# A change to a kernel

A Trainium2 kernel in Tile. Each change is traced through the code before it is run; then its result is given, and at the end why.

## The inputs

From the reference program:

~~~python
D_MODEL = 1024
BATCH = 1
SEQ = 1024
DEPTH = 2
N_HEADS = 16
N_KV_HEADS = 4
HEAD_DIM = 64
GROUP = N_HEADS // N_KV_HEADS
ATTN_WIDTH = N_HEADS * HEAD_DIM
KV_WIDTH = N_KV_HEADS * HEAD_DIM
WINDOW = 128
BLOCK = 128
ATTN_IN = 2 * ATTN_WIDTH + 2 * KV_WIDTH
POOL_WIDTH = D_MODEL
POOL_WINDOWS = (2, 4, 8, 16)
N_POOL_GROUPS = len(POOL_WINDOWS)
POOL_GC = POOL_WIDTH // N_POOL_GROUPS
POOL_IN = 2 * POOL_WIDTH
N_MIXERS = 2
N_A = (DEPTH + 1) // 2
N_B = DEPTH // 2
EPS = 1e-6
DEPTH_2 = 1
GRID_W = 64
N_META = 16
NA_HEADS = 8
NA_HEAD_DIM = 64
NA_WIDTH = NA_HEADS * NA_HEAD_DIM
NA_WIN_H = 8
NA_WIN_W = 16
HG_HEADS = 4
HG_DK = 128
HG_DV = 128
HG_KDIM = HG_HEADS * HG_DK
HG_VDIM = HG_HEADS * HG_DV
HG_CHUNK = 16
D_FF = 4 * D_MODEL
IN_SPLIT = (NA_WIDTH, NA_WIDTH, NA_WIDTH,
            HG_KDIM, HG_KDIM, HG_KDIM, HG_VDIM, HG_VDIM,
            D_MODEL, D_MODEL)
IN_COLS = sum(IN_SPLIT)
_drawn_inputs = setup_inputs
def setup_inputs(seed=0):
    out = dict(first_inputs(seed))
    for name, value in second_inputs(seed + 1).items():
        if name != "x":
            out[name + "_2"] = value
    return out
def setup_inputs(seed=0):
    import zlib
    import numpy as np
    out = dict(_drawn_inputs(seed))
    spreads = {}
    factors = {'attn_sinks': 8.0, 'hg_norm_2': 3.246, 'na_rpb_2': 8.0, 'hg_lb_logits_2': 3.477}
    for name, (base, spread) in spreads.items():
        noise = np.random.default_rng([zlib.crc32(name.encode()), seed]).standard_normal(out[name].shape)
        drawn = base * np.exp(spread * noise) if base else spread * noise
        out[name] = __import__('jax').numpy.asarray(drawn.astype(out[name].dtype))
    for name, factor in factors.items():
        out[name] = (out[name] * factor).astype(out[name].dtype)
    return out
~~~

## The kernel

This version passes the check below. Parts that the changes do not touch are left out, as marked.

~~~python
import itertools
from contextlib import ExitStack
import concourse.bass as bass
import concourse.tile as tile
from concourse import mybir
from concourse.masks import make_identity
from concourse._compat import with_exitstack
F32 = mybir.dt.float32
F32R = mybir.dt.float32r
BF16 = mybir.dt.bfloat16
U8 = mybir.dt.uint8
I32 = mybir.dt.int32
# ... lines 13 to 15 left out
PSUM = bass.MemoryType.PSUM
P = 128
T = 1024
D = 1024
NT = T // P
KT = D // P
NM = 16
# ... lines 23 to 25 left out
def fused_kernel(tc, a, out, stop=None, dbg=None):
    nc = tc.nc
    ctx = ExitStack()
    def f(x):
        return x.bitcast(F32)
    def dump(name, ap):
        if dbg is not None and name in dbg:
            nc.sync.dma_start(out=dbg[name], in_=ap)
    const = ctx.enter_context(tc.tile_pool(name="const", bufs=1))
    small = ctx.enter_context(tc.tile_pool(name="small", bufs=6))
    wpool = ctx.enter_context(tc.tile_pool(name="wpool", bufs=3))
# ... lines 37 to 42 left out
    def load_w(*parts):
        raw = wpool.tile([P, 1024], F32, name="wraw", bufs=3)
        for view, src in parts:
            nc.sync.dma_start(out=view(raw), in_=src)
        return raw
    def split_w(view, shape, cut=1):
        n = 1
        for s in shape:
            n *= s
        hi = wpool.tile([P, 1024], F32R, name="whi")
        lo = wpool.tile([P, 1024], F32R, name="wlo")
        hv, lv = hi[:, :n], lo[:, :n]
        if len(shape) == 2:
            hv = hv.rearrange("p (a b) -> p a b", a=shape[0])
            lv = lv.rearrange("p (a b) -> p a b", a=shape[0])
        elif len(shape) == 3:
            hv = hv.rearrange("p (a b c) -> p a b c", a=shape[0], b=shape[1])
            lv = lv.rearrange("p (a b c) -> p a b c", a=shape[0], b=shape[1])
        n = shape[0] // cut
        for i in range(0, shape[0], n):
            nc.scalar.copy(out=hv[:, i:i + n], in_=view[:, i:i + n])
            nc.gpsimd.tensor_tensor(out=lv[:, i:i + n], in0=view[:, i:i + n], in1=f(hv[:, i:i + n]), op=ALU.subtract)
        return hv, lv
    def cols(w, c0):
        return (lambda r: r.rearrange("p (k c) -> p k c", k=KT), w[:, c0:c0 + P].rearrange("(k p) c -> p k c", p=P))
    def w_cols(w, c0):
        raw = load_w(cols(w, c0))
        return split_w(raw.rearrange("p (k c) -> p k c", k=KT), [KT, P])
    def w_rows(w, r0, nk, c0, nc_):
        per = 1024 // nc_
        outs = []
        for i in range(0, nk, per):
            n = min(per, nk - i)
            ra = r0 + i * P
            raw = load_w((lambda r: r[:, :n * nc_].rearrange("p (k c) -> p k c", k=n),
                          w[ra:ra + n * P, c0:c0 + nc_].rearrange("(k p) c -> p k c", p=P)))
            h, l = split_w(raw[:, :n * nc_].rearrange("p (k c) -> p k c", k=n), [n, nc_])
            outs += [(h[:, j, :], l[:, j, :]) for j in range(n)]
        return outs
    def mm3(ps, terms, first=True, last=True, chain=False):
# ... lines 83 to 91 left out
    def split_evac(hi, lo, src, lo_eng=None):
        nc.scalar.copy(out=hi, in_=src)
        return (lo_eng or nc.vector).tensor_tensor(out=lo, in0=src, in1=f(hi), op=ALU.subtract)
    def newton(hv, rv, wv, out=None):
# ... lines 96 to 105 left out
    def small3(c):
        return [small.tile([P, c], F32, name=f"{v}{c}", bufs=6 if c in (1, 4) else 1) for v in ("hx", "r", "w")]
    def rsqrt(ss, n, rows=P):
        hx, r, w_ = small3(ss.shape[-1])
        nc.vector.tensor_scalar(out=hx[:rows], in0=ss[:rows], scalar1=0.5 / n, scalar2=0.5 * EPS, op0=ALU.mult,
                                op1=ALU.add)
        newton(hx[:rows], r[:rows], w_[:rows])
        return r
    def rnorm(src, n, pool, tag="junk", rows=P, **kw):
        junk = pool.tile([P, 1024], BF16, name=tag, **kw)
        ss = small.tile([P, 1], F32, name="ss")
        nc.scalar.activation(out=junk[:rows, :src.shape[-1]], in_=src, func=AF.Square, accum_out=ss[:rows])
        return rsqrt(ss, n, rows)
    class XT:
# ... lines 120 to 122 left out
        def at(self, k, sl):
            i = int(sl.start >= self.cut)
            assert i or sl.stop <= self.cut
            if i not in self.h:
                self.h[i] = xt.tile([P, KT, 512 if i else 528], F32R, name=f"xh{i}")
                self.l[i] = xt.tile([P, KT, 512 if i else 528], F32R, name=f"xl{i}")
            v = slice(sl.start - i * self.cut, sl.stop - i * self.cut)
            return self.h[i][:, k, v], self.l[i][:, k, v]
    def transposed(alloc, xn, gcol, xx, t0, off=0):
# ... lines 132 to 144 left out
    def pieces_fm(ps_pool, xx, w, evac, cs=slice(0, T), cut=1):
        got, kn = [], KT // cut
        def one(sl, i):
# ... lines 148 to 150 left out
            if i == 0:
                got[1:] = [ps_pool.tile([P, 512], F32, name="mm")]
            v = got[1][:, :sl.stop - sl.start]
            mm3(v, [((w_[0][:, k, :], w_[1][:, k, :]), xx.at(k, sl))
                    for k in range(i * kn, (i + 1) * kn)], i == 0, i == cut - 1)
            if i == cut - 1:
                evac(v, sl)
        return [lambda sl=sl, i=i: one(sl, i) for sl in spans(cs) for i in range(cut)]
    def proj_fm(ps_pool, w, xx, evac, cs=slice(0, T)):
        run(pieces_fm(ps_pool, xx, lambda: w, evac, cs))
    def run(calls):
        for c_ in calls:
            c_()
    H0, H1, LO, HI = slice(0, 512), slice(512, T), slice(0, 4), slice(4, 8)
    added, loads, made = [None], [None], [None]
    def bank():
# ... lines 167 to 180 stand in the diff
    def split_into(t_, parts):
        for i in range(2):
            made[:] = [split_evac(t_[:, 2 * i:2 * i + 2, :], t_[:, 4 + 2 * i:6 + 2 * i, :], parts[i])]
        return t_
    def split_b(b_):
        res = []
        for i in range(2):
            hi, lo = [wpool.tile([P, 1024], F32R, name=n).rearrange("p (k c) -> p k c", k=2) for n in ("whi", "wlo")]
            split_evac(hi, lo, b_[i], nc.gpsimd)
            res.append((hi, lo))
        return res
    def times(banks, s_, w_, first, by_t=False, rows=range(4)):
        for i, t in [(i, t) for t in rows for i in range(2)] if by_t else [(i, t) for i in range(2) for t in rows]:
# ... lines 194 to 198 left out
    def in_two(t_):
        return [t_[:, 2 * i:2 * i + 2, :] for i in range(2)]
    def split_a(tag, parts):
        return split_into(xt.tile([P, KT, 512], F32R, name=tag), parts)
    def split_group(view, n):
        hv, lv = [wpool.tile([P, 1024], F32R, name=m)[:, :n * P].rearrange("p (k c) -> p k c", k=n)
                  for m in ("whi", "wlo")]
        nc.scalar.copy(out=hv, in_=view)
# ... lines 207 to 209 left out
        ps = bank()
# ... lines 211 to 213 left out
    class Rows:
        def __init__(self, tiles, ss, junk):
            self.x, self.ss, self.junk = tiles, ss, junk
        def at(self, t, ch):
            return self.x[t][:, ch * 512:ch * 512 + 512]
        def squares(self, t, ch):
            i = 4 * ch + t % 4
            nc.scalar.activation(out=self.junk()[:, :512], in_=self.at(t, ch), func=AF.Square,
                                 accum_out=self.ss[t // 4][:, i:i + 1])
        def scale(self, t0, n, r):
            for j in range(n):
                for m, csl in enumerate((slice(0, 512), slice(512, D)) if n == 1 else (slice(0, D),)):
                    x_ = self.x[t0 + j][:, csl]
                    if (j + m) % 2:
                        a_ = nc.scalar.activation(out=x_, in_=x_, func=AF.Copy, scale=r[:, j:j + 1])
                    else:
                        v_ = nc.vector.tensor_scalar_mul(x_, x_, r[:, j:j + 1])
            return a_.ins, v_.ins
        def norms(self, t0, n):
            i, ss = t0 % 4, self.ss[t0 // 4]
            vec(ss[:, i:i + n], ss[:, i:i + n], ss[:, 4 + i:4 + i + n], ALU.add)
            return self.scale(t0, n, rsqrt(ss[:, i:i + n], D))
    def turn_half(xx, rows, gcol, k, a11=None, off=0, na=4):
        ps = turned(rows[:4], k)
        h, l = xx.at(k, slice(off, off + 512))
        nc.scalar.activation(out=h, in_=ps, func=AF.Copy, scale=gcol[:, k:k + 1])
        nc.vector.scalar_tensor_tensor(out=l, in0=ps, scalar=gcol[:, k:k + 1], in1=f(h), op0=ALU.mult,
# ... lines 241 to 254 stand in the diff
            act[f"S{i}"] = lambda k, i=i: (sh[i][0][:, k, :], sh[i][1][:, k, :])
        def product(ps, s_, w_, first):
            mm3(ps, [((w_[0][:, k, :], w_[1][:, k, :]), act[s_](k)) for k in range(4)], first, True, chain=True)
        def first_two(p, w_):
            b_, a_ = bank(), bank()
            product(b_, "A11", [v[:, LO, :] for v in w_], True)
            c_ = res.copy(p, "11", b_)
            product(a_, "A12", [v[:, HI, :] for v in w_], True)
            res.add(p, "11", c_, a_)
            return b_
        def raw():
            return wpool.tile([P, 1024], F32, name="wraw", bufs=3).rearrange("p (k c) -> p k c", k=KT)
        def load_raw(p, i):
            if p >= npr:
                return None
            r_ = raw_tile() if p else raw()
            loads[:] = [nc.sync.dma_start(out=r_, in_=cols(w, col(p, i))[1])]
            return r_
        def weight_sums(r1, r2, tt):
            vec(r2[:, LO], r2[:, LO], r2[:, HI], ALU.subtract)
# ... lines 275 to 282 stand in the diff
            ga, gb = gcol[:, j:j + 1], gcol[:, 4 + j:5 + j]
            s3, a21, s2 = stage(), stage(), stage()
            def fused(out_, ps, g_, y_, op):
                nc.vector.scalar_tensor_tensor(out=out_, in0=ps, scalar=g_, in1=y_, op0=ALU.mult, op1=op)
            fused(s3, pa, ga, a11(j), ALU.subtract)
            nc.scalar.activation(out=a21, in_=pa, func=AF.Copy, scale=ga)
            fused(s2, pb, gb, s3, ALU.add)
            split_evac(sh[2][0][:, j, :], sh[2][1][:, j, :], s2)
            fused(a21, pb, gb, a21, ALU.add)
            split_evac(*xx.at(j, H1), a21)
# ... lines 293 to 305 stand in the diff
                banks[j + 1] = [turned(rows[4:], j + 1 + k) for k in (0, 4)]
# ... lines 307 to 312 stand in the diff
            open_[p] = first_two(p, wf[p])
        opened()
        def pair(p, r1, r2, tt=None):
            if p:
                tt = raw()
                if p not in open_:
                    open_[p] = first_two(p, split_group(r1, KT))
                with tc.issue_after(ready.pop(p)):
                    done = weight_sums(r1, r2, tt)
                if p + 1 < NF:
                    ready[p + 1] = done
            res.opened(p)
            b_, c_ = open_.pop(p), bank()
            g = split_group(tt, KT)
            product(b_, "S2", [v[:, LO] for v in g], False)
            c12 = res.copy(p, "12", b_)
            product(c_, "S1", [v[:, HI] for v in g], True)
# ... lines 330 to 344 left out
        for p in range(npr):
            res.start(p)
            rs[p + 2] = pair(p, *rs.pop(p))
    x = a["x"][0]
    lay = ExitStack()
    otp = lay.enter_context(tc.tile_pool(name="otp", bufs=1))
    ot = otp.tile([P, KT, T], F32, name="ot")
    for t in range(NT):
        nc.sync.dma_start(out=ot[:, t, :], in_=x[t * P:(t + 1) * P, :])
        if t == 3:
            wk0 = load_w(cols(a["attn_w_in"][0], 1024))
            wk1 = load_w(cols(a["attn_w_in"][0], 1024 + P))
    vecs = const.tile([P, 56], F32, name="vecs")
    g_attn, g_pool, c_scale = vecs[:, 0:8], vecs[:, 8:16], vecs[:, 16:24]
    g_mix, g_mlp = vecs[:, 24:32], vecs[:, 32:40]
    rfin = const.tile([P, NT], F32, name="rfin")
    lb = const.tile([P, 2, 2, 4], F32, name="lb")
    lm = const.tile([P, 2, 4], F32, name="lm")
    w_in, w_out = a["attn_w_in"][0], a["attn_w_out"][0]
    w_pin, w_mix, w_pout = a["pool_w_in"][0], a["pool_w_mix"][0], a["pool_w_out"][0]
    dram = ctx.enter_context(tc.tile_pool(name="dram", bufs=1, space=bass.MemoryType.DRAM))
    d_x1 = dram.tile([NT, P, D], F32, name="d_x1")
    d_m = {n: dram.tile([P, 4, 512], F32, name=f"d_m{n}") for n in ("A11", "A12", "A22", "S1", "S2", "S3", "S4")}
    def split_ot(cs, hfs, eng):
        for c in cs:
            for hf in hfs:
                sl = slice(hf * 512, hf * 512 + 512)
                split_evac(*oo.at(c, sl), ot[:, c, sl], eng)
    def out_weights(kp, ch):
        parts = []
        for k in range(2):
            c = kp * 2 + k
            for j in range(2):
                r0 = (8 * (c // 4) + 4 * j + c % 4) * 64
                parts.append((lambda r, j=j, k=k: r[64 * j:64 * j + 64, k * 512:(k + 1) * 512],
                              w_out[r0:r0 + 64, ch * 512:ch * 512 + 512]))
        raw = load_w(*parts)
        h, l = split_w(raw.rearrange("p (k c) -> p k c", k=2), [2, 512])
        return [(h[:, k, :], l[:, k, :]) for k in range(2)]
    def out_piece(ps_pool, kp, ws, dst, t):
        ps = ps_pool.tile([P, 512], F32, name="mm")
# ... lines 386 to 388 left out
    with lay:
        with ExitStack() as ph:
            kv = ph.enter_context(tc.tile_pool(name="kv", bufs=1))
            qp = ph.enter_context(tc.tile_pool(name="qp", bufs=2))
            sp = ph.enter_context(tc.tile_pool(name="sp", bufs=3))
            SB = 3
            psm = ph.enter_context(tc.tile_pool(name="psm", bufs=6 - SB, space=PSUM))
            psa = ph.enter_context(tc.tile_pool(name="psa", bufs=2, space=PSUM))
            rows = f(qp.tile([P, T], F32R, name="q4", bufs=4)[:64, :P])
            sink = kv.tile([P, 16], F32, name="sink")
            nc.scalar.dma_start(out=rows[:8, :], in_=a["norm_g"][0].rearrange("(k p) -> k p", p=P))
            r0 = 8
# ... lines 401 to 415 left out
            xx = XT()
            def w_pair(base, c):
                c0 = base + (c // 4) * 512 + (c % 4) * 64
                src = w_in.rearrange("(k p) c -> p k c", p=P)
                raw = load_w(*[(lambda r, j=j: r.rearrange("p (k j c) -> p k j c", k=KT, j=2)[:, :, j, :],
                                src[:, :, c0 + j * 256:c0 + j * 256 + 64]) for j in range(2)])
                return split_w(raw.rearrange("p (k c) -> p k c", k=KT), [KT, P])
            qs = {}
# ... lines 424 to 431 left out
            def squares(t0, n):
                ssq = small.tile([P, n], F32, name="nm" if n == 2 else "ss4")
                for i in range(n):
                    junk = sp.tile([P, 1024], BF16, name="s")
# ... lines 436 to 468 left out
            lv = vecs[:, 40:56].rearrange("p (a l h) -> p a l h", a=2, l=2)
# ... lines 470 to 491 left out
            def scores(c, b):
# ... lines 493 to 504 left out
                for n in range(3):
                    for j in range(2):
                        rows = slice(64 * j, 64 * j + 64)
# ... lines 508 to 526 left out
                ph_ = sp.tile([P, 2, 2, P], F32R, name="ph", bufs=2)
# ... lines 528 to 530 left out
            def values(c, b, pt):
# ... lines 532 to 537 left out
                for j in range(2):
                    rows = slice(64 * j, 64 * j + 64)
# ... lines 540 to 543 left out
            fill, ss, tm_ = {}, {}, {}
# ... lines 545 to 573 left out
        xp = ExitStack()
        ctx.callback(xp.close)
        ur = xp.enter_context(tc.tile_pool(name="ur", bufs=1, side="right"))
        psm = xp.enter_context(tc.tile_pool(name="psm", bufs=8, space=PSUM))
        def u_tile(dt=F32):
            return ur.tile([P, 16 + T], dt, name="u", bufs=3)
        def s_tile(dt=F32):
            return ur.tile([P, 16 + T], dt, name="sum", bufs=3)
        def z_tile():
            return ur.tile([P, T], F32, name="z", bufs=2)
        def raw_tile():
            return ur.tile([P, KT, P], F32, name="raw", bufs=4)
        ea = ur.tile([P, 3, 512], F32, name="ea")
        X = Rows([z_tile() for _ in range(2)] + [u_tile()[:, :T] for _ in range(2)]
                 + [raw_tile().rearrange("p k c -> p (k c)") for _ in range(4)],
                 [ur.tile([P, 8], F32, name=f"nss{h}") for h in range(2)], lambda: ea[:, 0, :])
        fa = [s_tile() for _ in range(2)]
        def a11(j):
# ... lines 592 to 601 left out
        for kp in range(2):
            for ch in range(2):
                ws = out_weights(kp, ch) if ch else ws0[kp]
                for t in range(0 if ch else 4, NT):
                    out_piece(psm, kp, ws, X.at(t, ch), t)
        xx = XT()
        for h in range(2):
            for ch in range(2):
                ws = out_weights(2, ch)
                for t in range(4 * h, 4 * h + 4):
                    out_piece(psm, 2, ws, X.at(t, ch), t)
            ws = [out_weights(3, ch) for ch in range(2)]
            if h:
                with tc.issue_after(scaled[0]):
                    wu0 = w_cols(w_pin, 0)
            for i in range(4):
                t = 4 * h + i
                for ch in range(2):
                    out_piece(psm, 3, ws[ch], X.at(t, ch), t)
                    X.squares(t, ch)
                nc.sync.dma_start(out=d_x1[t], in_=X.x[t])
                if t == 3:
                    scaled = X.norms(0, 4)
                if t == 6:
                    X.norms(4, 3)
                for k in ((0, 1, 2), (3, 4, 5), (6, 7), ())[i] if h else ():
                    turn_half(xx, X.x, g_pool, k, a11)
        scaled = X.norms(7, 1)
    if stop == "attn":
        ctx.close()
        return
    w2 = a["w_in_2"][0]
    d_h = dram.tile([NT, P, D], F32, name="d_h")
    d_na = dram.tile([4, P, T], F32, name="d_na")
    d_hg = dram.tile([4, P, T], F32, name="d_hg")
    d_y = dram.tile([8, P, T], F32, name="d_y")
    d_gate = dram.tile([16, P, T], F32, name="d_gate")
# ... lines 639 to 652 stand in the diff
                       allow_small_or_imprecise_dtypes=True)
        for g in range(4):
            nc.gpsimd.tensor_scalar_min(cnt[:, g, :], cnt[:, g, :], float(2 << g))
        rp = pn.tile([P, 127], F32, name="rp")
        nc.gpsimd.memset(rp, 0.0)
        nc.gpsimd.dma_start(out=rp[:120, 48:79], in_=a["na_rpb_2"][0].rearrange("h r c -> (h r) c"))
        slots, sts, EARLY = [], itertools.count(), (2, 3, 4)
        def stage():
            if not slots:
                slots.extend(t_[:, n:n + 512] for t_ in (u_tile(), u_tile(), z_tile(), s_tile()) for n in (0, 512))
            return slots[next(sts) % 8]
        def opened():
# ... lines 665 to 670 left out
        class Pooled:
            def __init__(self):
                self.t, self.pp, self.todo = {}, {}, []
            def steps(self, n=2):
                for c_ in self.todo[:n]:
                    c_()
                del self.todo[:n]
            def dst(self, p, key):
                j, sl = int(key[1]) - 1, slice(int(key[0]) * 512 - 512, int(key[0]) * 512)
                if (p, j) not in self.t:
                    self.t[p, j] = z_tile() if p % 2 else u_tile()
                    if p % 2 == 0:
                        nc.gpsimd.memset(self.t[p, j][:, :16], 0.0)
                t_ = self.t[p, j]
                return t_[:, sl] if p % 2 else t_[:, 16 + sl.start:16 + sl.stop]
            def start(self, p):
# ... lines 687 to 693 stand in the diff
            def copy(self, p, key, ps):
                if key != "11":
                    self.steps(1)
                c_ = ea[:, p - 2, :] if p in EARLY and key == "11" else self.dst(p, key)
                nc.scalar.copy(out=c_, in_=ps)
                return c_
            def add(self, p, key, c_, ps):
                added[:] = [vec(c_, c_, ps, ALU.add)]
                if p % 2 and (p, key) != (3, "11"):
                    nc.scalar.activation(out=c_, in_=c_, func=AF.Silu)
                if key != "11":
                    self.steps()
# ... lines 706 to 712 stand in the diff
                    c_ = self.dst(p, "11")
                    nc.scalar.activation(out=c_, in_=ea[:, p - 2, :], func=AF.Silu if p % 2 else AF.Copy)
                if p % 2:
                    self.steps(len(self.todo))
                else:
# ... lines 718 to 725 stand in the diff
                    vec(nxt[:, lo:], cur[-1][:, lo:], cur[-1][:, lo - step:16 + T - step], ALU.add)
                    cur.append(nxt)
                def less_u():
                    pr, c_ = u[:, 16:], cur[-1]
                    first = small.tile([P, 16], F32, name="first", bufs=2)
                    vec(first, c_[:, 16:32], cnt[:, g, :], ALU.mult)
                    vec(pr[:, :16], first, u[:, 16:32], ALU.subtract)
# ... lines 733 to 746 stand in the diff
                mm3(ps, [((wm[k][0][:, j * P:(j + 1) * P], wm[k][1][:, j * P:(j + 1) * P]),
# ... lines 748 to 798 stand in the diff
        load_x(1, 1)
        load_x(1, 0)
        nc.gpsimd.dma_start(out=fg, in_=a["final_g"].partition_broadcast(P))
        x2 = XT(NM)
        nc.gpsimd.dma_start(out=mt[:NM], in_=a["meta_tokens_2"])
        def square(t, ch, i):
            c = 4 * ch + t % 4
            nc.scalar.activation(out=junk, in_=X.at(t, ch), func=AF.Square, accum_out=ss[t // 4][i][:, c:c + 1])
        def add_p(banks, h, ch, done=False, rows=range(4)):
            for i in rows:
                t = 4 * h + i
                dst = X.at(t, ch)
                vec(dst, dst, banks[i], ALU.add)
# ... lines 812 to 817 left out
        def second_norms(t0, n):
# ... lines 819 to 821 left out
            hx, r_, w_ = small3(2 * n)
# ... lines 823 to 840 left out
        ops = split_b(w21)
# ... lines 842 to 845 left out
        times(A_, oa[1], ops, True)
        with tc.issue_after(made[0].ins):
            less(w11, w11, w12)
        ops = o6, split_b(w11)
        o5 = split_a("xh0", in_two(ring["S1"]))
        load_m("S3")
        less(w21, w21, w11)
        less(w11, w22, w11)
        add_p(A_, 0, 0, True)
        times(B, *ops, False)
        ops = o5, split_b(w11)
        o4 = split_a("xh1", in_two(ring["A22"]))
        add_p(B, 0, 1)
        C = banks4()
# ... lines 860 to 866 stand in the diff
        ops = split_a("xl1", in_two(ring["S3"])), split_b(w12)
        t4 = list(zip(*[in_two(mp.tile([P, 4, 512], F32R, name=n, bufs=b)) for n, b in (("ub", 3), ("w22", 1))]))
        for i in range(2):
            split_evac(*t4[i], w21[i])
        add_p(C, 0, 1, True)
        scaled = second_norms(0, 4)
        meta_into_xt()
        wg = []
        for n, ks in enumerate(((), (), (), (0, 1, 2), (3, 4), (5, 6), (7,), ())):
            t = [n % 4]
            if n < 4:
                times(B, *ops, False, True, t)
                with tc.issue_after(scaled[1]):
                    add_p(B, 1, 1, True, t)
            else:
                times(B, o4, t4, False, True, t)
                add_p(B, 1, 0, True, t)
            for k in ks:
                turn_half(x2, X.x, g_mix, k, off=NM)
            if n in (1, 4):
# ... lines 887 to 895 stand in the diff
            ps = turned(X.x[4:], k)
            h, l = x2.at(k, slice(NM + 512, TM))
            nc.scalar.activation(out=h, in_=ps, func=AF.Copy, scale=g_mix[:, k:k + 1])
            nc.vector.scalar_tensor_tensor(out=l, in0=ps, scalar=g_mix[:, k:k + 1], in1=f(h), op0=ALU.mult,
                                           op1=ALU.subtract)
        gate0[1]()
        gate1[1]()
# ... lines 903 to 908 stand in the diff
        pc = ph.enter_context(tc.tile_pool(name="pc", bufs=1))
        sp = ph.enter_context(tc.tile_pool(name="sp", bufs=4))
        bp = ph.enter_context(tc.tile_pool(name="bp", bufs=2))
        qp = ph.enter_context(tc.tile_pool(name="qp", bufs=2))
        psm = ph.enter_context(tc.tile_pool(name="psm", bufs=2, space=PSUM))
        pst = ph.enter_context(tc.tile_pool(name="pst", bufs=2, space=PSUM))
        pss = ph.enter_context(tc.tile_pool(name="pss", bufs=4, space=PSUM))
        rm = pc.tile([P, 2, 12], F32, name="rm")
        nc.gpsimd.memset(rm, 0.0)
        def keep(view, step, base, cm):
            nc.gpsimd.affine_select(out=view, in_=view, pattern=[[step, view.shape[-1]]], base=base,
# ... lines 920 to 935 left out
        for ty, sl, op, lim in ((0, slice(0, 32), ALU.is_lt, -8.0), (0, slice(16, 32), ALU.is_gt, 7.0),
                                (1, slice(0, 32), ALU.is_lt, 0.0), (1, slice(0, 32), ALU.is_gt, 15.0),
                                (2, slice(0, 16), ALU.is_lt, 8.0), (2, slice(0, 32), ALU.is_gt, 23.0)):
# ... lines 939 to 942 left out
            be = bp.tile([P, 16, 48], F32, name="be")
# ... lines 944 to 962 left out
        qs, kraw = {}, {}
# ... lines 964 to 1000 left out
        def na_scores(u, a_, bs):
# ... lines 1002 to 1004 left out
            for n in range(3):
                for j in range(2):
                    rows = slice(64 * j, 64 * j + 64)
                    nc.tensor.matmul(sps[j], lhsT=(ql if n == 2 else qh)[rows, qsl],
                                     rhs=(kl if n == 1 else kh)[rows, ksl], start=n == 0, stop=n == 2)
            ss = []
# ... lines 1011 to 1029 left out
                p_h = sp.tile([P, 2, 2, P], F32R, name="ph")
# ... lines 1031 to 1047 left out
        be, us = {}, {}
# ... lines 1049 to 1065 left out
        ss, tm_ = {}, {}
# ... lines 1067 to 1095 left out
    if stop == "na":
        with tc.tile_pool(name="dbg", bufs=1) as dp:
# ... lines 1098 to 1102 left out
    with ExitStack() as ph:
        pc = ph.enter_context(tc.tile_pool(name="pc", bufs=1))
        gp = ph.enter_context(tc.tile_pool(name="gp", bufs=2))
        psm = ph.enter_context(tc.tile_pool(name="psm", bufs=2, space=PSUM))
        psa = ph.enter_context(tc.tile_pool(name="psa", bufs=4, space=PSUM))
        pst = ph.enter_context(tc.tile_pool(name="pst", bufs=2, space=PSUM))
        H, GB = 512, 4
# ... lines 1110 to 1158 left out
            def tile(self, name, hf, shape=None, bufs=2):
                if (name, hf) not in self.t:
                    self.t[name, hf] = gp.tile(shape or [P, 2, H], F32, name=name, bufs=bufs)
                return self.t[name, hf]
# ... lines 1163 to 1180 left out
                            self.tile("QS", token_part(sl)[0], [P, H]), ps), TOK, 2))
# ... lines 1182 to 1321 left out
            st = gp.tile([P, 512], F32, name="gate", bufs=GB)
# ... lines 1323 to 1353 left out
        st = head.scan()
        weave(st[:3] + last + st[3:-1], fill[:-4])
        for c_ in (fill[-4], st[-1], fill[-3], *head.ends(), fill[-2], fill[-1]):
            c_()
    if stop == "hg":
        with tc.tile_pool(name="dbg", bufs=1) as dp:
# ... lines 1360 to 1368 left out
    x0p = ctx.enter_context(tc.tile_pool(name="x0p", bufs=1))
    st = ctx.enter_context(tc.tile_pool(name="st", bufs=1, side="right", reuse_waits="tile"))
# ... lines 1371 to 1373 left out
    fa = x0p.tile([P, 8, 512], F32, name="fa")
# ... lines 1375 to 1378 left out
    psm = ctx.enter_context(tc.tile_pool(name="psm", bufs=8, space=PSUM))
    xx = XT()
    stb = st.tile([P, 10, 512], F32, name="st")
    sts, held = itertools.count(), {}
    def stage(hold=None):
        i = next(i for i in (n % 10 for n in sts) if i not in held.values())
        if hold is not None:
            held[hold] = i
        return stb[:, i, :]
    X = Rows([x_[:, i, :] for x_ in (xa, xb) for i in range(4)],
             [st.tile([P, 8], F32, name=f"nss{h}") for h in range(2)],
             lambda: st.tile([P, 1024], BF16, name="junk", bufs=1))
    with ExitStack() as ph:
        mp = ph.enter_context(tc.tile_pool(name="mp", bufs=1))
        a21, a22, w12, w22 = [mp.tile([P, 4, 512], F32, name=n) for n in ("a21", "a22", "w12", "w22")]
        mix = {(0, 0): fa[:, 0:4, :], (0, 1): fa[:, 4:8, :], (1, 0): a21, (1, 1): a22}
        wv = w_o.rearrange("(q j p) c -> p q j c", j=2, p=P)
# ... lines 1396 to 1405 left out
        def add_x(banks, h, ch, first=True, done=False, rows=range(4)):
# ... lines 1407 to 1418 left out
        def load_x(*ts):
            for t in ts:
                nc.sync.dma_start(out=X.x[t], in_=d_h[t])
# ... lines 1422 to 1424 left out
        w12, w22 = in_two(w12), in_two(w22)
        w21 = in_two(stb[:, 4:8, :])
        a11, a12 = mix[0, 0], mix[0, 1]
# ... lines 1428 to 1444 left out
        ops = split_b(w11)
        s2 = stb[:, 0:4, :]
# ... lines 1447 to 1450 left out
        ops = split_b(w21)
# ... lines 1452 to 1459 left out
        ops = o6, split_b(w11)
# ... lines 1461 to 1465 left out
        ops = o5, split_b(w11)
# ... lines 1467 to 1470 left out
        ops = split_a("xl0", in_two(a12)), split_b(w22)
        add_x(C, 1, 1)
        times(C, *ops, False, True)
        ops = split_a("xl1", in_two(a11)), split_b(w12)
# ... lines 1475 to 1477 left out
        wu0 = load_w(cols(w_up, 0))
        add_x(C, 0, 1, False, True)
        scaled = X.norms(0, 4)
        with tc.issue_after(scaled[0]):
            wu0 = split_w(wu0.rearrange("p (k c) -> p k c", k=KT), [KT, P])
        for n, ks in enumerate(((), (), (0, 1, 2), (3, 4), (5, 6), (7,), (), ())):
# ... lines 1484 to 1493 left out
            if n == 6:
                scaled = X.norms(4, 3)
        scaled = X.norms(7, 1)
    xa_.close()
    def copy_out(ps, hold=None):
        c_ = stage(hold)
        nc.scalar.copy(out=c_, in_=ps)
# ... lines 1501 to 1511 left out
    def load_w2(c):
        wx = xt.tile([P, KT, 512], F32, name="xh1")
        w12, w22 = [[wx[:, 4 * n + 2 * i:4 * n + 2 * i + 2, :] for i in range(2)] for n in range(2)]
# ... lines 1515 to 1518 left out
    stores, wp2, w11 = [], None, None
    with ExitStack() as ph:
        xs = ph.enter_context(tc.tile_pool(name="xs", bufs=1, reuse_waits="tile"))
        sh = {i: [xs.tile([P, 4, 512], F32R, name=f"s{i}{n}") for n in "hl"] for i in (2, 3, 4)}
        def raw_tile():
            return wp2.tile([P, KT, P], F32, name="raw")
        def opened():
            nonlocal wp2
            x1_.close()
            wp2 = ph.enter_context(tc.tile_pool(name="wp2", bufs=4, side="right", reuse_waits="tile"))
        class Squares:
            def __init__(self):
                self.u = {}
            def start(self, p):
                nonlocal w11
                if p == NPR - 2:
                    load_a(0)
                    load_a(1)
                if p == NPR - 1:
                    w11 = load_w11(wd, 0)
            def opened(self, p):
                pass
            def copy(self, p, key, ps):
                return copy_out(ps, p if key == "11" else None)
            def add(self, p, key, c_, ps):
                c_ = self.u[p, key] = activated(add_bank(c_, ps))
                nc.scalar.dma_start(out=d_u["A" + key][:, p, :], in_=c_)
            def last(self, p, ps):
                u11, u12, u22 = [self.u.pop((p, k)) for k in ("11", "12", "22")]
                u21 = activated(ps)
                order = loads[-1].ins
                for s_, c_, x_, y_, op in (("S3", u11, u21, u11, ALU.subtract), ("S1", u21, u21, u22, ALU.add),
                                           ("S2", stage(), u22, u11, ALU.add)):
                    vec(c_, x_, y_, op)
                    stores.append((d_u[s_][:, p, :], c_))
                vec(u12, u12, c_, ALU.subtract)
                stores.append((d_u["S4"][:, p, :], u12))
                if p < NPR - 1:
                    store(order)
                held.pop(p)
        def activated(src):
            c_ = src if src.tensor.name.startswith("st") else stage()
            nc.scalar.activation(out=c_, in_=src, func=AF.Relu)
            nc.scalar.activation(out=c_, in_=c_, func=AF.Square)
            return c_
        def store(order):
            with tc.issue_after(order):
                for dst, src in stores:
# ... lines 1567 to 1573 stand in the diff
        ba = ph.enter_context(tc.tile_pool(name="ba", bufs=1, side="right", reuse_waits="tile"))
        blocks.append(ba.tile([P, 4, 512], F32, name="ub"))
        nf = ba.tile([P, D], F32, name="nf")
        fin = {}
        def half_done(t, ch):
            g = t if t >= 4 else 0
            if g not in fin:
                fin[g] = st.tile([P, 8], F32, name="fin", bufs=5)
            csl = slice(ch * 512, ch * 512 + 512)
            i = 4 * ch + (t if t < 4 else 0)
            junk = st.tile([P, 1024], BF16, name="junk", bufs=1)
            nc.scalar.activation(out=junk[:, csl], in_=X[:, t, csl], func=AF.Square, accum_out=fin[g][:, i:i + 1])
            if (t, ch) != (NT - 1, 0):
                nc.gpsimd.tensor_tensor(out=X[:, t, csl], in0=X[:, t, csl], in1=nf[:, csl], op=ALU.mult)
        def finish(t, n):
            ss = fin[t]
# ... lines 1590 to 1602 left out
        def load_w21(c):
            return load_d([bb.tile([P, 2, 512], F32, name="wb") for _ in range(2)], wd, 1, 0, c)
        def load_x(h, ch):
            for t in range(4 * h, 4 * h + 4):
                nc.sync.dma_start(out=X[:, t, ch * 512:ch * 512 + 512], in_=d_x[t][:, ch * 512:ch * 512 + 512])
# ... lines 1608 to 1612 left out
        w21 = load_w21(0)
        w12, w22 = load_w2(0)
# ... lines 1615 to 1620 left out
        def into(banks, h, ch, done=False):
            for t in range(4):
                dst = X[:, 4 * h + t, ch * 512:ch * 512 + 512]
# ... lines 1624 to 1630 left out
        ops = operands(0, w11)
        for c in range(NCH):
# ... lines 1633 to 1650 left out
            if not last:
                w11 = load_w11(wd, c + 1)
# ... lines 1653 to 1658 left out
            if not last:
                w12, w22 = load_w2(c + 1)
# ... lines 1661 to 1668 left out
            if not last:
                w21 = w21_
# ... lines 1671 to 1692 left out
~~~

## The check

Each version is built for the chip and then run in the instruction-level simulator with its race detector on. The run must end, and the outputs must be finite and agree with the reference within bounds. A version can fail by a data race, a semaphore race, a deadlock, NaN or inf, wrong values, a read of memory that it has not written, or a refusal by the build. The simulator fills memory that was never written with NaN and refuses most reads of bytes that still belong to an earlier tile. Tile gives a tile its slot at its first write; tiles of one tag take their slots in the order in which the code first writes them, while other ready work may be reordered; a deadlock over slots is found when the kernel is built.

## Change 1, to the kernel above

~~~diff
--- before.py
+++ after.py
@@ -167,14 +167,14 @@
         return psm.tile([P, 512], F32, name="mm")
     def vec(out_, x_, y_, op):
         return nc.vector.tensor_tensor(out=out_, in0=x_, in1=y_, op=op)
-    def load_d(dst, w, j, n, c=0):
+    def load_d(dst, w, j, n, c=0, qs=(0, 2)):
         for i in range(2):
-            q = 4 * c + 2 * i
+            q = 4 * c + qs[i]
             loads[:] = [nc.sync.dma_start(out=dst[i], in_=w[:, q:q + 2, j, n * 512:n * 512 + 512])]
         return dst
-    def load_w11(w, c=0):
+    def load_w11(w, c=0, qs=(0, 2)):
         return load_d([wpool.tile([P, 1024], F32, name="wraw", bufs=3).rearrange("p (k c) -> p k c", k=2)
-                       for _ in range(2)], w, 0, 0, c)
+                       for _ in range(2)], w, 0, 0, c, qs)
     def less(out_, x_, y_):
         for i in range(2):
             nc.vector.tensor_tensor(out=out_[i], in0=x_[i], in1=y_[i], op=ALU.subtract)
@@ -241,14 +241,7 @@
                                        op1=ALU.subtract)
         if a11 is not None and k < na:
             nc.scalar.activation(out=a11(k), in_=ps, func=AF.Copy, scale=gcol[:, k:k + 1])
-    def pair_weights(w, col, n, w0, scaled):
-        wf = [w0]
-        with tc.issue_after(scaled):
-            for p in range(1, n):
-                r_ = load_w(cols(w, col(p, 0)))
-                wf.append(split_w(r_.rearrange("p (k c) -> p k c", k=KT), [KT, P], cut=2 if p == 1 else 1))
-        return wf
-    def project_pairs(w, col, npr, xx, sh, gcol, rows, a11, a12, stage, raw_tile, opened, res, w0, scaled, NF=5):
+    def project_pairs(w, col, npr, xx, sh, gcol, rows, a11, a12, stage, raw_tile, opened, res, w0, scaled, NF):
         act = {"A11": lambda k: xx.at(k, H0), "A12": lambda k: xx.at(4 + k, H0), "A22": lambda k: xx.at(4 + k, H1),
                "S1": lambda k: xx.at(k, H1)}
         for i in (2, 3, 4):
@@ -275,8 +268,15 @@
             vec(tt[:, LO], r1[:, LO], r2[:, LO], ALU.subtract)
             vec(tt[:, HI], r2[:, HI], tt[:, LO], ALU.subtract)
             return vec(r1[:, HI], r1[:, HI], tt[:, LO], ALU.subtract).ins
-        open_ = {0: first_two(0, w0)}
-        wf = pair_weights(w, col, NF, w0, scaled)
+        open_, wf = {0: first_two(0, w0)}, {}
+        def split_first(p):
+            r_ = load_w(cols(w, col(p, 0))).rearrange("p (k c) -> p k c", k=KT)
+            hv, lv = [wpool.tile([P, 1024], F32R, name=m).rearrange("p (k c) -> p k c", k=KT) for m in ("whi", "wlo")]
+            for sl in (LO, HI):
+                split_evac(hv[:, sl], lv[:, sl], r_[:, sl])
+            wf[p] = hv, lv
+        with tc.issue_after(scaled):
+            split_first(1)
         r0 = [load_raw(0, i) for i in range(2)] + [raw()]
         def sums(j):
             pa, pb = banks.pop(j)
@@ -293,13 +293,13 @@
             h, l = xx.at(4 + j, H1)
             nc.scalar.activation(out=h, in_=pb, func=AF.Copy, scale=gb)
             fused(l, pb, gb, f(h), ALU.subtract)
-            split_evac(sh[3][0][:, j, :], sh[3][1][:, j, :], s3, nc.gpsimd)
+            split_evac(sh[3][0][:, j, :], sh[3][1][:, j, :], s3)
             h, l = xx.at(4 + j, H0)
             a_, there = a12(j)
             if not there:
                 nc.gpsimd.tensor_tensor(out=a_, in0=f(h), in1=f(l), op=ALU.add)
             nc.vector.tensor_tensor(out=s2, in0=a_, in1=s2, op=ALU.subtract)
-            split_evac(sh[4][0][:, j, :], sh[4][1][:, j, :], s2, nc.gpsimd)
+            split_evac(sh[4][0][:, j, :], sh[4][1][:, j, :], s2)
         banks = {0: [turned(rows[4:], k) for k in (0, 4)]}
         for j in range(4):
             if j < 3:
@@ -307,6 +307,8 @@
             if 0 < j < NF:
                 open_[j] = first_two(j, wf[j])
             sums(j)
+            if j + 2 < NF:
+                split_first(j + 2)
             if j == 1:
                 ready = {1: weight_sums(*r0)}
         for p in range(4, NF):
@@ -639,14 +641,15 @@
     d_rpb = dram.tile([8 * 15 + 8, 16, 127], F32, name="d_rpb")
     TOK = slice(NM, NM + T)
     MTOK = [slice(0, 264), slice(264, 528), slice(528, TM)]
-    def gate(ps_pool, pool, g, cut=1, bufs=2, name="gate", w=None):
+    def gate(ps_pool, pool, g, cut=1, bufs=2, w=None):
         def ev(ps, sl):
-            st = pool.tile([P, T if name == "z" else 512], F32, name=name, bufs=bufs)[:, :512]
+            st = pool() if callable(pool) else pool.tile([P, 512], F32, name="gate", bufs=bufs)
             nc.scalar.activation(out=st, in_=ps, func=AF.Tanh if g < 8 else AF.Sigmoid, scale=0.5 if g < 8 else 1.0)
             nc.sync.dma_start(out=d_gate[g][:, sl.start - NM:sl.stop - NM], in_=st)
         return pieces_fm(ps_pool, x2, lambda: w or w_cols(w2, 4096 + g * P), ev, TOK, cut)
     with ExitStack() as ph:
-        pn = ph.enter_context(tc.tile_pool(name="pn", bufs=1))
+        pn_ = ExitStack()
+        pn = pn_.enter_context(tc.tile_pool(name="pn", bufs=1))
         sh = {i: [pn.tile([P, 4, 512], F32R, name=f"s{i}{n}") for n in "hl"] for i in (2, 3, 4)}
         cnt = pn.tile([P, 4, 16], F32, name="cnt")
         nc.gpsimd.iota(cnt, pattern=[[0, 4], [1, 16]], base=1, channel_multiplier=0,
@@ -687,7 +690,7 @@
                 pass
             def opened(self, p):
                 if p and p % 2 == 0:
-                    mix(p // 2 - 1)
+                    mix(GO[p // 2 - 1], p // 2 - 1)
                 self.steps()
                 if p == 5:
                     bias_table()
@@ -706,7 +709,7 @@
             def last(self, p, ps):
                 c_ = self.dst(p, "21")
                 if p % 2:
-                    nc.scalar.activation(out=c_, in_=ps, func=AF.Silu)
+                    ended[:] = [nc.scalar.activation(out=c_, in_=ps, func=AF.Silu).ins, added[0].ins]
                 else:
                     nc.scalar.copy(out=c_, in_=ps)
                 if p in EARLY:
@@ -718,8 +721,11 @@
                     self.pp[p // 2] = {}
                     for j in (1, 0):
                         self.todo += self.pooled(p // 2, j)
+                    n = len(self.todo) // 2
+                    self.todo.insert(n + 1, self.todo.pop(n - 1))
             def pooled(self, g, j):
-                u, win, cur = self.t.pop((2 * g, j)), 2 << g, []
+                q, g = g, GO[g]
+                u, win, cur = self.t.pop((2 * q, j)), 2 << g, []
                 cur.append(u)
                 def doubled(step):
                     nxt, lo = s_tile(), 2 * step - 1
@@ -733,14 +739,15 @@
                     nc.vector.scalar_tensor_tensor(out=pr[:, 16:], in0=c_[:, 32:], scalar=1.0 / win, in1=u[:, 32:],
                                                    op0=ALU.mult, op1=ALU.subtract)
                 def cut():
-                    self.pp[g][j] = s_tile(F32R)[:, :T], u_tile(F32R)[:, :T]
-                    split_evac(*self.pp[g][j], u[:, 16:])
+                    self.pp[q][j] = s_tile(F32R)[:, :T], u_tile(F32R)[:, :T]
+                    split_evac(*self.pp[q][j], u[:, 16:])
                 return [lambda k=k: doubled(1 << k) for k in range(g + 1)] + [less_u, cut]
+        GO, ended = (2, 3, 0, 1), []
         pooled = Pooled()
         GM = {"A11": (0, 0), "A12": (1, 0), "A22": (1, 1)}
-        def mix(g):
-            wm, pp = w_rows(w_mix[g], 0, 2, 0, 256), pooled.pp.pop(g)
-            zs = [pooled.t.pop((2 * g + 1, j)) for j in range(2)]
+        def mix(g, q):
+            wm, pp = w_rows(w_mix[g], 0, 2, 0, 256), pooled.pp.pop(q)
+            zs = [pooled.t.pop((2 * q + 1, j)) for j in range(2)]
             m = {(j, h): zs[j][:, h * 512:h * 512 + 512] for j in range(2) for h in range(2)}
             for j, h in ((0, 0), (1, 0), (0, 1), (1, 1)):
                 ps = bank()
@@ -748,51 +755,58 @@
                           [t_[:, h * 512:h * 512 + 512] for t_ in pp[k]]) for k in range(2)])
                 nc.vector.scalar_tensor_tensor(out=m[j, h], in0=ps, scalar=c_scale[:, 2 * g + j:2 * g + j + 1],
                                                in1=m[j, h], op0=ALU.mult, op1=ALU.mult)
-                if g == 3 and not h:
+                if q == 3 and not h:
                     split_evac(oa[j][:, 3, :], oa[j][:, 7, :], m[j, h])
-                if g < 3 or (j, h) == (1, 1):
+                if q < 3 or (j, h) == (1, 1):
                     for n, v in GM.items():
                         if v == (j, h):
-                            nc.sync.dma_start(out=d_m[n][:, g, :], in_=m[j, h])
+                            nc.sync.dma_start(out=d_m[n][:, q, :], in_=m[j, h])
             s2 = s_tile()[:, :512]
             for n, c_, x_, y_, op in (("S3", m[0, 0], m[0, 1], m[0, 0], ALU.subtract),
                                       ("S1", m[0, 1], m[0, 1], m[1, 1], ALU.add), ("S2", s2, m[1, 1], m[0, 0], ALU.add),
                                       ("S4", m[1, 0], m[1, 0], s2, ALU.subtract)):
                 vec(c_, x_, y_, op)
-                nc.sync.dma_start(out=d_m[n][:, g, :], in_=c_)
+                nc.sync.dma_start(out=d_m[n][:, q, :], in_=c_)
         wv = w_pout.rearrange("(q j p) c -> p q j c", j=2, p=P)
-        project_pairs(w_pin, lambda p, i: (p % 2) * 1024 + (p // 2 * 2 + i) * P, 8, xx, sh, g_pool, X.x, a11,
-                      lambda j: (stage(), False), stage, raw_tile, opened, pooled, wu0, scaled[0])
-        w11 = load_w11(wv)
+        project_pairs(w_pin, lambda p, i: (p % 2) * 1024 + (2 * GO[p // 2] + i) * P, 8, xx, sh, g_pool, X.x, a11,
+                      lambda j: (stage(), False), stage, raw_tile, opened, pooled, wu0, scaled[0], 5)
+        pn_.close()
+        mp = ph.enter_context(tc.tile_pool(name="mp", bufs=1, reuse_waits="tile"))
+        w21, w22, w12 = [in_two(mp.tile([P, 4, 512], F32, name=n)) for n in ("w21", "w22", "w12")]
+        QS = (GO[0], GO[2])
+        w11 = load_w11(wv, 0, QS)
         oa = [xt.tile([P, KT, 512], F32R, name=n) for n in ("xh0", "xl0")]
+        ra = {}
         for j, n in enumerate(("A11", "A12")):
             for q, nq in ((0, 2), (2, 1)):
-                r_ = raw_tile().rearrange("p k c -> p (k c)")[:, :nq * 512].rearrange("p (k c) -> p k c", k=nq)
+                r_ = ra[j, q] = raw_tile().rearrange("p k c -> p (k c)")[:, :nq * 512].rearrange("p (k c) -> p k c", k=nq)
                 nc.sync.dma_start(out=r_, in_=d_m[n][:, q:q + nq, :])
-                split_evac(oa[j][:, q:q + nq, :], oa[j][:, 4 + q:4 + q + nq, :], r_)
-        mix(3)
-        ops = split_b(w11)
-    xp.close()
-    with ExitStack() as ph:
-        mp = ph.enter_context(tc.tile_pool(name="mp", bufs=1, reuse_waits="tile"))
-        psm = ph.enter_context(tc.tile_pool(name="psm", bufs=8, space=PSUM))
-        X = Rows([mp.tile([P, D], F32, name=f"X{t}") for t in range(NT)], None, None)
-        junk = mp.tile([P, 512], F32, name="junk")
+        load_d(w21, wv, 1, 0, 0, QS)
+        load_d(w22, wv, 1, 1, 0, QS)
+        load_d(w12, wv, 0, 1, 0, QS)
+        with tc.issue_after(ended[0]):
+            for (j, q), r_ in ra.items():
+                nq = r_.shape[1]
+                h_, l_ = oa[j][:, q:q + nq, :], oa[j][:, 4 + q:4 + q + nq, :]
+                nc.scalar.copy(out=h_, in_=r_)
+                with tc.issue_after(ended[1]):
+                    vec(l_, r_, f(h_), ALU.subtract)
+            ops = split_b(w11)
+        X = Rows([raw_tile().rearrange("p k c -> p (k c)") for _ in range(4)], None, None)
+        def load_x(h, ch):
+            for t in range(4 * h, 4 * h + 4):
+                nc.sync.dma_start(out=X.at(t, ch), in_=d_x1[t][:, ch * 512:ch * 512 + 512])
+        load_x(0, 0)
+        mix(GO[3], 3)
+        X.x += [z_tile() for _ in range(2)] + [u_tile()[:, :T] for _ in range(2)]
+        junk = ea[:, 0, :]
         ss = [[mp.tile([P, 8], F32, name=f"nss{h}{i}") for i in range(2)] for h in range(2)]
-        w21, w22, w12 = [in_two(mp.tile([P, 4, 512], F32, name=n)) for n in ("w21", "w22", "w12")]
-        fg, mt = [mp.tile([P, D], F32, name=n) for n in ("fg", "mt")]
-        load_d(w21, wv, 1, 0)
-        load_d(w22, wv, 1, 1)
-        load_d(w12, wv, 0, 1)
+        fg, mt = [s_tile()[:, :D] for _ in range(2)]
         ring = {}
         def load_m(n):
             ring[n] = mp.tile([P, 4, 512], F32, name="ub", bufs=3)
             nc.sync.dma_start(out=ring[n], in_=d_m[n])
-        def load_x(h, ch):
-            for t in range(4 * h, 4 * h + 4):
-                nc.sync.dma_start(out=X.at(t, ch), in_=d_x1[t][:, ch * 512:ch * 512 + 512])
         load_m("S2")
-        load_x(0, 0)
         load_m("S1")
         load_x(0, 1)
         load_m("A22")
@@ -860,7 +874,10 @@
         times(C, *ops, True)
         ops = split_a("xl0", in_two(ring["S4"])), split_b(w22)
         with tc.issue_after(made[0].ins):
-            r = rnorm(mt[:NM], D, mp, "mjunk", rows=NM)
+            mj = ea[:, 1:, :].rearrange("p a b -> p (a b)")
+            sm_ = small.tile([P, 1], F32, name="ss")
+            nc.scalar.activation(out=mj[:NM], in_=mt[:NM], func=AF.Square, accum_out=sm_[:NM])
+            r = rsqrt(sm_, D, NM)
             nc.vector.tensor_scalar_mul(mt[:NM], mt[:NM], r[:NM])
         add_p(C, 1, 1)
         times(C, *ops, False, True)
@@ -887,9 +904,9 @@
                 wg.append(w_cols(w2, 4096 + len(wg) * P))
             if n == 6:
                 second_norms(4, 3)
-        zp = ph.enter_context(tc.tile_pool(name="zp", bufs=2))
+        gt, gts = mp.tile([P, 4, 512], F32, name="w21"), itertools.count()
         scaled = second_norms(7, 1)
-        gate0, gate1 = [gate(psm, zp, g, w=wg[g]) for g in range(2)]
+        gate0, gate1 = [gate(psm, lambda: gt[:, next(gts) % 4, :], g, w=wg[g]) for g in range(2)]
         gate0[0]()
         gate1[0]()
         for k in range(KT):
@@ -903,6 +920,7 @@
         with tc.issue_after(scaled[0]):
             wk0_ = w_cols(w2, 512)
         last = scaled
+    xp.close()
     xx = x2
     with ExitStack() as ph:
         kp = ph.enter_context(tc.tile_pool(name="kp", bufs=1))
@@ -1567,7 +1585,7 @@
                     nc.sync.dma_start(out=dst, in_=src)
             stores.clear()
         project_pairs(w_up, lambda p, i: (2 * p + i) * P, NPR, xx, sh, g_mlp, X.x, lambda j: fa[:, j, :],
-                      lambda j: (fa[:, 4 + j, :], True), stage, raw_tile, opened, Squares(), wu0, scaled[0])
+                      lambda j: (fa[:, 4 + j, :], True), stage, raw_tile, opened, Squares(), wu0, scaled[0], 4)
     with ExitStack() as ph:
         bb = ph.enter_context(tc.tile_pool(name="bb", bufs=4, reuse_waits="tile"))
         X = ph.enter_context(tc.tile_pool(name="xpool3", bufs=1, reuse_waits="tile")).tile([P, NT, D], F32, name="X3")
~~~

### Trace

1. The hunks in order.
- `load_d`/`load_w11` gain `qs`, which picks the 2-block row starts of `w`.
- `pair_weights` goes, and `NF` becomes a required argument.
- `split_first(p)` replaces it. It uses tags `wraw`, `whi`, `wlo`, once before `r0` and then inside the `j` loop.
- The splits of `sh[3]` and `sh[4]` move from GpSimd to Vector.
- `gate` takes a callable for its tile.
- `pn` gets its own stack `pn_`.
- `GO = (2, 3, 0, 1)` permutes pool groups in `mix`, `pooled` and the `col` lambda.
- The `todo` list has one entry moved.
- The tail keeps `xp` open and places `X`, `fg`, `mt`, `junk` in `ur` tiles. `mp` opens earlier.
- `mjunk` moves to `ea`, the gate stage to `w21`, and `xp.close()` moves later.
- The second `project_pairs` call passes 4.

2. `load_d` with `QS = (GO[0], GO[2]) = (2, 0)`: `dst[0]` gets row groups 2:4 and `dst[1]` gets 0:2. `mix(GO[q], q)` stores group `GO[q]` in `d_m[n][:, q, :]`, so slots 0,1 hold groups 2,3 and slots 2,3 hold groups 0,1. The contraction pairs agree. `c_scale`, `w_mix`, `cnt` and `win` take the true `g`; `t`, `pp` and `d_m` take `q`. The permutation is consistent inside these functions.

3. Does the permutation also reach the first weights? `col(0, 0)` is now `0*1024 + (2*2+0)*128 = 512`. The preloaded weights come from `wu0 = w_cols(w_pin, 0)`, printed and in no hunk. `open_, wf = {0: first_two(0, w0)}, {}` multiplies A11 and A12 by columns 0..127, while `load_raw(0, 0)` and `load_raw(0, 1)` fetch columns 512 and 640. The `"11"` result of pair 0 is a group-0 value kept as group 2, and the same bank is continued by `product(b_, "S2", ..., False)` with the column-512 sums. Nothing printed reassigns `wu0`. The values would be finite and wrong in the `"11"` block of pair 0, in the `"12"` copy, and in the `"22"` and `"21"` results that the same bank goes into. That is one fault, met only if the kernel builds and runs.

4. Do `split_first`'s slots suffice for `NF = 5`? Tag `wraw` has `bufs=3`: both `load_w` and `raw()` name `"wraw", bufs=3`. First writes in code order:
- `split_first(1)`: slot a. It is free once its copies and subtracts have read it.
- `r0 = [load_raw(0, i) for i in range(2)] + [raw()]`: for `p = 0`, `r_ = raw_tile() if p else raw()`, so r1 and r2 take slots b and c. The third `raw()`, tt, has no write yet and so no slot.
- j = 0: `sums(0)`, then `split_first(2)` as 0+2 < 5. It reuses slot a.
- j = 1: `first_two(1, wf[1])`, `sums(1)`, `split_first(3)`, again slot a. Then `ready = {1: weight_sums(*r0)}` first writes tt, which takes slot a after the third split has read it.
- j = 2: `first_two(2, wf[2])`, `sums(2)`, and 2+2 < 5, so `split_first(4)` asks for a fourth `wraw` while r1, r2 and tt hold b, c and a.
- j = 3: 5 < 5 is false, so no more.

5. When are those three released? tt is read by `g = split_group(tt, KT)` in `pair(0)`, which the code reaches only after the loop. r1 and r2 are changed in place by `weight_sums`: `r1[:, HI]` becomes W21 − tt[LO] and `r2[:, LO]` becomes W12 − W22. Of the seven products, the printed lines cover A11, A12, S2 and S1. The other three need `r1[:, HI]`, `r2[:, LO]` and `r2[:, HI]`, whose splitting lies in lines left out. The pair's tiles come in through `pair(p, *rs.pop(p))`, after the loop; the last reader of r1 or r2 is not in the printed loop. A value written in `weight_sums` and never read would make the previous passing result impossible.

6. Could `pair(0)` simply run ahead and release one? Its `split_group(tt, KT)` makes `whi` and `wlo` tiles. In that tag the order is w0, 1, 2, 3, 4, then group tt. Tiles of one tag are first written in code order, so the group's `whi` write comes after `split_first(4)`'s `whi` write. That write is `split_evac(hv[:, sl], lv[:, sl], r_[:, sl])`, reading the fourth `wraw`, which has no slot until r1, r2 or tt is released. All their final readers that split them go through later `whi` tiles. The cycle is: raw 4 waits for a release by `pair(0)`; the split in `pair(0)` waits behind `whi` of 4; `whi` of 4 waits for raw 4. No other ready work breaks it. In the old code `pair_weights` loaded all four raws before `r0` took any slot, so each could be consumed and freed in turn.

7. Is `whi` itself short in that stretch? w0 is used by `first_two(0)`, 1 at j = 1, 2 at j = 2, and 3 at j = 3. Split 4's `whi` reuses the slot of 1, already freed at j = 1. That tag closes, so the shortage is in `wraw` alone. In the second call `NF = 4` stops at `split_first(3)`, before tt's write, and the three slots suffice exactly there.

8. The moved `todo` entry, taken with g = 2: n = 5. `self.todo.pop(n - 1)` removes j=1's `cut`, and the insertion at 6 puts it after two doublings of j=0. Its `s_tile` wants the slot of j=1's third sum, whose last reader `less_u` is already issued; `u` of j=1 frees after the cut. For g = 0 it lands after j=0's `less_u`, still after its own. This one holds.

9. The Vector splits in `sums` read `s3` and `s2`, which the earlier `fused` and subtract wrote in SBUF; the hi/lo operands are SBUF float32r and fp32 views. Legal for the Vector engine.

10. The tail. `mj = ea[:, 1:, :]` flattens to 1024 columns, and `junk = ea[:, 0, :]` is separate. The two are disjoint, and `mj` is written as a throwaway output. `fg` and `mt` take two `s_tile` slots after `mix(GO[3], 3)`, whose own `s2` and `pp` tiles have ended by then. The `w21` gate tile takes the slot after `w21`'s last `split_evac(*t4[i], w21[i])`. No further fault appears in the printed lines.

11. Weighing: the `wraw` cycle in the first `project_pairs` call is fixed by slot counts and code order, and it is found when the kernel is built, ahead of any number. The stale `w_cols(w_pin, 0)` would give wrong values if the build got through. The forecast is a deadlock over slots, with wrong values as the second possibility.

Verdict before the run: it deadlocks (chance of passing: 2 in 100).

### Result

The version deadlocked.

~~~text
DeadlockException: Deadlock detected!
Tile raw_5384 (needed by I-5385, InstDMACopy from kernel.py::264) is waiting for a slot of tag 'raw' (without tag= or offset=, a tile's tag is its name) of pool 'ur' (bufs=4); all of that tag's slots are held by raw_5245, raw_5247, raw_5286, raw_5318.
Tile wraw_5164 (needed by I-5165, InstDMACopy from kernel.py::46) is waiting for a slot of tag 'wraw' (without tag= or offset=, a tile's tag is its name) of pool 'wpool' (bufs=3); all of that tag's slots are held by wraw_4987, wraw_4989, wraw_4991.
If the tiles on a line above must be live at the same time, raise bufs= for their tag or give some of them another tag.
  line 1707, in kernel: with _tile.TileContext(nc) as tc:
~~~

## Trying a fix

Steps 4 to 6 found it: wraw_5164 is `split_first(4)`'s raw; wraw_4987, wraw_4989, wraw_4991 are r1, r2, tt; raw_5384 queues behind them. The sums must follow the last early split. Step 3's stale `wu0` is mended too: pair 0 starts at column 512.

~~~diff
--- before.py
+++ after.py
@@ -310,5 +310,5 @@
             if j + 2 < NF:
                 split_first(j + 2)
-            if j == 1:
+            if j == NF - 3:
                 ready = {1: weight_sums(*r0)}
         for p in range(4, NF):
@@ -616,5 +616,5 @@
             if h:
                 with tc.issue_after(scaled[0]):
-                    wu0 = w_cols(w_pin, 0)
+                    wu0 = w_cols(w_pin, 512)
             for i in range(4):
                 t = 4 * h + i
~~~

For NF = 5 the sums move to j = 2, so split 4 takes the third `wraw` slot and tt takes it afterwards; with NF = 4 they stay at j = 1. No tile or byte is added, and PSUM use is unchanged. Column 512 matches `col(0, 0)`. The remaining risk is a fault in the rearranged tail that the deadlock hid. A pass is more likely than not. Chance of passing: 77 in 100.

The patched version passed the check.

The run confirms the two edits together; neither was tested alone, so no run shows that the column edit was needed, and nothing ran on a chip. The patch cures the fault for the check. It gives up the earlier place of pair 0's weight sums, ahead of split 4. "The sums must follow" is too strong: another `wraw` slot would also break the cycle, space permitting. The literal 512 repeats `GO[0]` and should be derived from it.

## Why change 1 failed

Tiles of one tag are first written in code order, as the check states, so a `whi` write of `pair(0)` cannot pass that of the last early split. A `wraw` slot whose last readers come only in `pair(0)` therefore cannot serve that split. Before the change, `pair_weights` stood ahead of `r0`, so each first-weight raw was requested before the pair's own tiles took slots.

The second fault, found by recounting and shown by no run, has its rule too: weights loaded ahead must use the columns that `col(0, 0)` names.

On a chip. The build stops while the instructions are being ordered, so no program exists and nothing reaches a chip.

The trace in hindsight. The forecast was right, by the cause that the message supports. Steps 4 to 6 decided it.

Step 3 is false in "Nothing printed reassigns `wu0`": the printed `wu0 = load_w(cols(w_up, 0))` does, after the first call. Its finding, columns 0 against 512, recounts right. The failing build stopped before any value, and the patched version mends the column, so no run shows what the stale one would give.

Step 5 rested on left-out lines for the other three products and, by its own words, on the earlier passing result. Its last sentence is false as a rule: a value that is written and never read makes no result wrong, so a pass alone does not show that it is read. The result bears out that no reader in those lines released r1 or r2 in time. Steps 8 to 10 were not settled by the failing build; the patched version passed with those hunks in place, together and not one by one.

To carry over. When a load-and-split that used to run ahead is moved into a loop, count the slots of its tag held by tiles whose last readers come only after the loop, and check whether those readers must write another tag behind the stalled split.
